# A change to a kernel

A Trainium2 kernel in Tile for eight cores. Each change is traced through the code before it is run; then its result is given, and at the end why.

## The inputs

From the reference program:

~~~python
D_MODEL = 2048
BATCH = 1
SEQ = 256
DEPTH = 2
PLE_DIM = 256
D_FF = 4 * D_MODEL
EPS = 1e-6
SB_HEADS = 8
SB_HEAD_DIM = D_MODEL // (2 * SB_HEADS)
SB_BLOCK = 128
SB_W = SB_HEADS * SB_HEAD_DIM
GLA_HEADS = 8
GLA_DV = D_MODEL // (2 * GLA_HEADS)
GLA_DK = GLA_DV // 2
GLA_GATE_RANK = 16
GLA_TAU = 16.0
GLA_CHUNK = 64
GLA_K = GLA_HEADS * GLA_DK
GLA_V = GLA_HEADS * GLA_DV
AB_SPLITS = [SB_W, 2 * SB_W, 3 * SB_W, 3 * SB_W + GLA_K, 3 * SB_W + 2 * GLA_K,
             3 * SB_W + 2 * GLA_K + GLA_V, 3 * SB_W + 2 * GLA_K + GLA_V + GLA_GATE_RANK]
AB_IN = 3 * SB_W + 2 * GLA_K + 2 * GLA_V + GLA_GATE_RANK
AB_OUT = SB_W + GLA_V
SSD_INNER = 2 * D_MODEL
SSD_HEAD_DIM = 64
SSD_HEADS = SSD_INNER // SSD_HEAD_DIM
SSD_GROUPS = 8
SSD_STATE = 128
SSD_CONV = 4
SSD_CHUNK = 128
SSD_BC = SSD_GROUPS * SSD_STATE
SSD_CONV_DIM = SSD_INNER + 2 * SSD_BC
SSD_IN = SSD_INNER + SSD_CONV_DIM + SSD_HEADS
kernel_name = "hybrid_stickbreak_gla_ssd_block"
F32 = jnp.float32
~~~

The reference program's inputs, by name, type and shape, before any split over the cores:

~~~text
x: bfloat16 [1, 256, 2048]
p: bfloat16 [2, 1, 256, 256]
norm_mix: bfloat16 [2, 2048]
norm_mlp: bfloat16 [2, 2048]
ab_w_in: bfloat16 [1, 2048, 6160]
ab_w_gate_up: bfloat16 [1, 16, 512]
ab_b_gate: bfloat16 [1, 512]
ab_gla_norm: bfloat16 [1, 128]
ab_w_out: bfloat16 [1, 2048, 2048]
ssd_w_in: bfloat16 [1, 2048, 10304]
ssd_conv_w: bfloat16 [1, 4, 6144]
ssd_conv_b: bfloat16 [1, 6144]
ssd_dt_bias: bfloat16 [1, 64]
ssd_a_log: bfloat16 [1, 64]
ssd_d: bfloat16 [1, 64]
ssd_norm: bfloat16 [1, 4096]
ssd_w_out: bfloat16 [1, 4096, 2048]
mlp_w_up: bfloat16 [2, 2048, 8192]
mlp_w_down: bfloat16 [2, 8192, 2048]
ple_w_proj: bfloat16 [2, 256, 2048]
ple_w_gate: bfloat16 [2, 2048, 2048]
final_norm: bfloat16 [2048]
~~~

## The kernel

This version passes the check below. Parts that the changes do not touch are left out, as marked.

~~~python
from contextlib import ExitStack
import concourse.bass as bass
from concourse import mybir
BF = mybir.dt.bfloat16
F32 = mybir.dt.float32
I32 = mybir.dt.int32
AF = mybir.ActivationFunctionType
OP = mybir.AluOpType
AX = mybir.AxisListType
C8 = ("core_a", "core_b", "hbm")
GROUPS = [list(range(8))]
D = 2048
# ... lines 13 to 29 left out
def kernel(tc, ins, outs):
    nc = tc.nc
    V, S, P, T = nc.vector, nc.scalar, nc.gpsimd, nc.tensor
    out = outs[0]
    es = ExitStack()
    with es:
        cp = es.enter_context(tc.tile_pool(name="const", bufs=1))
# ... lines 37 to 40 left out
        pp = es.enter_context(tc.tile_pool(name="psum", bufs=8, space=bass.MemoryType.PSUM))
        def psum(shape, dt=F32):
            return pp.tile(shape, dt, name="ps", tag="ps")
        def bc(ap_, shape):
            return ap_.to_broadcast(shape)
        def rcv_tile(w=256):
            big_ = ap.tile([128, 8 * 258], BF, name="rcv", tag="rcv", bufs=4)
# ... lines 48 to 50 left out
        onesb = cp.tile([128, 128], BF, name="onesb")
        V.memset(onesb[:], 1.0)
        def warm(n):
            ps = psum([128, 4, 128])
            for i in range(n):
                T.matmul(ps[:], lhsT=onesb[:], rhs=bc(onesb[:].unsqueeze(1), [128, 4, 128]), start=True, stop=True)
# ... lines 57 to 75 left out
        def load_blk(shape, tag, src, kstep, cstep, bufs=None, name=None, depth=4, depth2=None):
# ... lines 77 to 82 left out
        def xload(t):
            x_t = ap.tile([128, 8 * 258], BF, name="rcv", tag="rcv", bufs=4)[:, 0:D]
# ... lines 85 to 88 left out
        g0r = cp.tile([32, 128], BF, name="g0r")
# ... lines 90 to 99 left out
        wgu = cp.tile([32, 64], BF, name="wgu")
# ... lines 101 to 107 left out
            sdma(xo_t[:], ins["x"][0, t * 128:(t + 1) * 128, bass.ds(pid * 256, 256)])
            xo.append(xo_t)
        for k in range(0, 16, 8):
            wdma(win[:, k:k + 8, SK:SK + 128], wsrc[:, k:k + 8, bass.ds(pid * 128 + 1024, 128)], 3)
        prm = cp.tile([64, 128], BF, name="prm")
        V.memset(prm[:], 0.0)
        sdma(prm[16:20, :], ins["norm_mlp"].rearrange("l (j p) -> (l j) p", p=128))
        sdma(prm[20:22, :], ins["norm_mix"][1, bass.ds(pid * 256, 256)].rearrange("(j p) -> j p", p=128))
        for k in range(0, 16, 8):
            wdma(win[:, k:k + 8, GO:GO + 128], wsrc[:, k:k + 8, bass.ds(pid * 128 + 5136, 128)], 3)
        sdma(prm[23:27, :], ins["ssd_norm"][0].rearrange("(j p) -> j p", p=128))
        cw = ins["ssd_conv_w"][0]
        for k in range(2):
            sdma(prm[27 + k * 6:31 + k * 6, :], cw[k, bass.ds(pid * 512, 512)].rearrange("(j p) -> j p", p=128))
        for k in range(0, 16, 8):
            wdma(win[:, k:k + 8, SV:SV + 128], wsrc[:, k:k + 8, bass.ds(pid * 128 + 2048, 128)], 3)
        for k in range(2, 4):
            sdma(prm[27 + k * 6:31 + k * 6, :], cw[k, bass.ds(pid * 512, 512)].rearrange("(j p) -> j p", p=128))
        for i in range(2):
            sdma(prm[31 + i:31 + i + 19:6, :], cw[:, bass.ds(pid * 128 + 4096 + 1024 * i, 128)])
        wout = wp.tile([128, 16, 256], BF, name="wout", tag="w8", bufs=4)
        wos = rowsrc(ins["ab_w_out"][0])
        for k in range(0, 8, 4):
            wdma(wout[:, k:k + 4, :], wos[:, k:k + 4, :])
        cbv = ins["ssd_conv_b"][0]
        sdma(prm[51:55, :], cbv[bass.ds(pid * 512, 512)].rearrange("(j p) -> j p", p=128))
        sdma(prm[55:56, :], cbv[bass.ds(pid * 128 + 4096, 128)].rearrange("(j p) -> j p", p=128))
        sdma(prm[56:57, :], cbv[bass.ds(pid * 128 + 5120, 128)].rearrange("(j p) -> j p", p=128))
        for k in range(8, 16, 4):
            wdma(wout[:, k:k + 4, :], wos[:, k:k + 4, :])
        ptw = ap.tile([128, D], BF, name="ptw", tag="payr", bufs=2)
        ptok = ptw[:, 0:1024].rearrange("p (l t c) -> p l t c", l=2, t=2)
        sdma(ptok[:], ins["p"][:, 0].rearrange("l (t q) c -> q l t c", q=128))
        wproj = ptw[:, 1024:2048].rearrange("p (l k c) -> p l k c", l=2, k=2)
        sdma(wproj[:], ins["ple_w_proj"].rearrange("l (k p) c -> p l k c", p=128))
        up = [None, None]
        dn = [None, None]
        wg = [None, None]
        up[0] = wp.tile([128, 16, 1024], BF, name="up", tag="up")
        def load_up0(cs, depth):
            for c in cs:
                for k in range(0, 16, 4):
                    wdma(up[0][:, k:k + 4, c:c + 256], rowsrc(ins["mlp_w_up"][0])[:, k:k + 4, c:c + 256], depth)
        load_up0((0, 256), 4)
        rows_b = cp.tile([128, 24], BF, name="rows_b")
        sdma(rows_b[:, 0:8], ins["ssd_dt_bias"][0].partition_broadcast(128))
        sdma(rows_b[:, 8:16], ins["ssd_a_log"][0].partition_broadcast(128))
        sdma(rows_b[:, 16:24], ins["ssd_d"][0].partition_broadcast(128))
        gfin = cp.tile([128, 256], BF, name="gfin")
        sdma(gfin[:], ins["final_norm"][:].partition_broadcast(128))
        def aff(tile_ap, pattern, cmp, fill, base, cm):
            P.affine_select(out=tile_ap, in_=tile_ap, pattern=pattern, compare_op=cmp, fill=fill, base=base,
                            channel_multiplier=cm)
        identf = cp.tile([128, 128], F32, name="identf")
        P.memset(identf[:], 0.0)
        aff(identf[:], [[-1, 128]], OP.not_equal, 1.0, 0, 1)
        identb = cp.tile([128, 128], BF, name="identb")
        V.tensor_copy(identb[:], identf[:])
        onesf = cp.tile([128, 128], F32, name="onesf")
        V.memset(onesf[:], 1.0)
        neghalf = cp.tile([128, 1], F32, name="neghalf")
        V.memset(neghalf[:], -0.5)
# ... lines 170 to 179 stand in the diff
        V.memset(sgn[0:64, :], 1.0)
        V.memset(sgn[64:128, :], -1.0)
        qsc = cp.tile([128, 1], F32, name="qsc")
        V.memset(qsc[0:64, :], 0.125)
        V.memset(qsc[64:128, :], 1.0)
        ga = a1.tile([32, 256], BF, name="ga", bufs=1)
        V.memset(ga[:], 1.0)
        ke = a1.tile([128, 3, 64], BF, name="ke", bufs=1)
        V.memset(ke[:], 0.0)
        warm(8)
        g0T = cp.tile([128, 32], F32, name="g0T")
        pps = psum([128, 32], BF)
        T.transpose(pps[:, 0:17], g0r[0:17, :], identb[0:17, 0:17])
        V.tensor_copy(g0T[:, 0:17], pps[:, 0:17])
        xT = a1.tile([128, 16, 256], BF, name="xT", bufs=1)
        h = [None, None]
        r0, sss = [], []
        for t in range(2):
            junk = junks[t]
            ss = ap.tile([128, 1], F32, name="ss")
            S.activation(junk[:], xs[t][:], AF.Square, accum_out=ss[:])
            sss.append(ss)
        for t in range(2):
            for q in range(4):
                ps = psum([128, 4, 128], BF)
                for k in range(4):
                    kk = q * 4 + k
                    T.transpose(ps[:, k, :], xs[t][:, kk * 128:(kk + 1) * 128], identb[:])
                if q != 3:
                    V.tensor_tensor(out=xT[:, q * 4:(q + 1) * 4, t * 128:(t + 1) * 128], in0=ps[:],
                                    in1=bc(g0T[:, q * 4:(q + 1) * 4].unsqueeze(2), [128, 4, 128]), op=OP.mult)
                else:
                    for k in range(4):
                        S.activation(xT[:, 12 + k, t * 128:(t + 1) * 128], ps[:, k, :], AF.Copy, scale=g0T[:, 12 + k:13 + k])
        for t in range(2):
            ss = sss[t]
            V.tensor_scalar(out=ss[:], in0=ss[:], scalar1=1.0 / D, scalar2=EPS, op0=OP.mult, op1=OP.add)
            r_ = ap.tile([128, 1], F32, name="r0")
            P.tensor_tensor(out=r_[:], in0=ss[:], in1=neghalf[:], op=OP.pow)
            r0.append(r_)
        big = cp.tile([128, 128], BF, name="big")
        V.tensor_scalar(out=big[:], in0=ge_rc[:], scalar1=1e30, scalar2=None, op0=OP.mult)
        nbig = cp.tile([128, 128], BF, name="nbig")
        V.tensor_scalar(out=nbig[:], in0=ge_rc[:], scalar1=-1e30, scalar2=None, op0=OP.mult)
        lebd = cp.tile([128, 128], F32, name="lebd")
        V.tensor_copy(lebd[:], le_rc[:])
        V.memset(lebd[0:64, 64:128], 0.0)
        gtbd = cp.tile([128, 128], F32, name="gtbd")
        V.tensor_copy(gtbd[:], gt_rc[:])
        V.memset(gtbd[64:128, 0:64], 0.0)
        cumT = cp.tile([128, 128], F32, name="cumT")
        V.tensor_scalar(out=cumT[:], in0=lebd[:], scalar1=-1.0 / 16, scalar2=None, op0=OP.mult)
        sfxT = cp.tile([128, 128], F32, name="sfxT")
        V.tensor_scalar(out=sfxT[:], in0=gtbd[:], scalar1=-1.0 / 16, scalar2=None, op0=OP.mult)
        le8 = cp.tile([128, 128], F32, name="le8")
        V.tensor_scalar(out=le8[:], in0=le_rc[:], scalar1=0.125, scalar2=None, op0=OP.mult)
        turn = {}
        def lane(key, n):
            turn[key] = turn.get(key, -1) + 1
            return f"{key}{turn[key] % n}"
        def gather(t, dst, src):
            with tc.collective(replica_groups=GROUPS, shared_outs=[dst[:]], sems=1, stream=lane(f"m{t}", 4)) as cc:
# ... lines 242 to 254 left out
        def tok_stat(src):
# ... lines 256 to 261 left out
            V.tensor_scalar(out=st[:], in0=ps[:], scalar1=1.0 / D, scalar2=EPS / 8, op0=OP.mult, op1=OP.add)
            return st
        def rsqrt_dg(s):
# ... lines 265 to 267 left out
            V.tensor_scalar(out=y[:].bitcast(I32), in0=s[:].bitcast(I32), scalar1=-0.5, scalar2=1597463007.0, op0=OP.mult, op1=OP.add)
            V.scalar_tensor_tensor(out=u[:], in0=y[:], scalar=s[:], in1=y[:], op0=OP.mult, op1=OP.mult)
            V.scalar_tensor_tensor(out=w[:], in0=u[:], scalar=-10.0 / 3, in1=u[:], op0=OP.add, op1=OP.mult)
            V.scalar_tensor_tensor(out=y[:], in0=w[:], scalar=5.0, in1=y[:], op0=OP.add, op1=OP.mult)
            V.scalar_tensor_tensor(out=u[:], in0=y[:], scalar=s[:], in1=y[:], op0=OP.mult, op1=OP.mult)
            V.scalar_tensor_tensor(out=y[:], in0=u[:], scalar=-64.0 / 3, in1=y[:], op0=OP.add, op1=OP.mult)
# ... lines 274 to 279 left out
        def stat_sum(statg):
            s = ap.tile([128, 1], F32, name="rs_s", bufs=2)
            V.tensor_reduce(out=s[:], in_=statg[:, :, 0], axis=AX.X, op=OP.add)
# ... lines 283 to 319 left out
        for t in range(2):
            T.transpose(psx[0:16, t, :], gl_s[:, t, :], identb[:])
# ... lines 322 to 332 left out
        V.tensor_scalar(out=mm[:], in0=psg[:], scalar1=-40.0, scalar2=None, op0=OP.max)
# ... lines 334 to 350 left out
        V.scalar_tensor_tensor(out=sqT[:], in0=psSQ[:], scalar=sc, in1=rb0[:], op0=OP.mult, op1=OP.mult)
        V.tensor_scalar(out=nsqT[:], in0=sqT[:], scalar1=-1.0, scalar2=None, op0=OP.mult)
# ... lines 353 to 357 left out
        V.scalar_tensor_tensor(out=egr[:], in0=egq[:], scalar=qsc[:], in1=rb0[:], op0=OP.mult, op1=OP.mult)
# ... lines 359 to 361 left out
        V.tensor_tensor(out=qd[:], in0=psq[0:64, :], in1=egr[0:64, :], op=OP.mult)
        ki = a1.tile([64, 256], BF, name="g_ki", bufs=1)
        V.tensor_tensor(out=ki[:], in0=psq[64:128, :], in1=egr[64:128, :], op=OP.mult)
        V.tensor_tensor(out=skT[:], in0=psSK[:], in1=rb0[:], op=OP.mult)
# ... lines 366 to 374 left out
        for i, (q, b) in enumerate(QK):
            T.matmul(zp[:, i, :], lhsT=skT[:, tks[b]], rhs=sqT[:, tks[q]], start=True, stop=(b != q))
            if b == q:
                T.matmul(zp[:, i, :], lhsT=identb[:], rhs=nbig[:], start=False, stop=True)
        sp = a1.tile([128, 3, 128], F32, name="s_sp", bufs=1)
        V.tensor_scalar(out=sp[:], in0=zp[:], scalar1=40.0, scalar2=None, op0=OP.min)
# ... lines 381 to 386 left out
        V.tensor_tensor(out=scT[:], in0=scp[:], in1=bc(lebd[:].unsqueeze(1), V2), op=OP.mult)
        st_b = a1.tile([64, 3, 128], BF, name="g_stb", bufs=1)
        state = None
        for c in range(3):
# ... lines 391 to 393 left out
            else:
                V.scalar_tensor_tensor(out=ns[:], in0=state[:], scalar=egq[0:64, c * 64 + 63:c * 64 + 64],
                                       in1=dst_[0:64, c, :], op0=OP.mult, op1=OP.add)
            S.copy(st_b[:, c, :], ns[:])
            state = ns
        V.tensor_tensor(out=sp[:], in0=zp[:], in1=sp[:], op=OP.max)
# ... lines 400 to 402 left out
        V.tensor_tensor(out=gg[:], in0=psGO[:], in1=rb0[:], op=OP.mult)
        m1 = a1.tile([128, 256], F32, name="go_m", bufs=1)
        V.tensor_scalar(out=m1[:], in0=gg[:], scalar1=-40.0, scalar2=None, op0=OP.max)
# ... lines 406 to 420 left out
        for i, (q, b) in enumerate(QK):
# ... lines 422 to 424 left out
            if b == q:
                T.matmul(cps[:, i, :], lhsT=identb[:], rhs=big[:], start=False, stop=False)
# ... lines 427 to 429 left out
        V.tensor_scalar(out=rr[:], in0=rrp[:], scalar1=1.0 / 128, scalar2=EPS, op0=OP.mult, op1=OP.add)
        S.activation(rr[:], rr[:], AF.Ln)
        S.activation(rr[:], rr[:], AF.Exp, scale=-0.5)
        V.scalar_tensor_tensor(out=m1[:], in0=gg[:], scalar=g0T[:, 16:17], in1=m1[:], op0=OP.mult, op1=OP.mult)
        V.tensor_tensor(out=ogn[:], in0=og[:], in1=rr[:], op=OP.mult)
# ... lines 435 to 462 left out
        prmT = cp.tile([128, 64], F32, name="prmT")
        pps = psum([128, 64], BF)
        T.transpose(pps[:], prm[:], identb[0:64, 0:64])
        V.tensor_copy(prmT[:], pps[:])
        for t in range(2):
            ps = psum([128, 2, 128], BF)
            for j in range(2):
                T.transpose(ps[:, j, :], xo[t][:, j * 128:(j + 1) * 128], identb[:])
# ... lines 471 to 476 left out
        for l in range(2):
            ps = psum([128, 2, 256], BF)
            for t in range(2):
                for k in range(2):
                    T.transpose(ps[:, k, tks[t]], ptok[:, l, t, k * 128:(k + 1) * 128], identb[:])
# ... lines 482 to 484 left out
        hpp = cp.tile([128, 2, 256], F32, name="hpp")
# ... lines 486 to 491 left out
        hppt = cp.tile([128, 2, 256], F32, name="hppt")
# ... lines 493 to 498 left out
        hppg = cp.tile([128, 2, 256], F32, name="hppg")
        for j in range(2):
            V.tensor_scalar(out=hppg[:, j, :], in0=hpp[:, j, :], scalar1=prmT[:, 20 + j:21 + j], scalar2=None, op0=OP.mult)
        def send(t, pay):
            rc = rcv_tile()
            gather(t, rc, pay)
            rcv[t] = rc
# ... lines 506 to 511 left out
        rcv = [None, None]
        stg = [None, None]
        for t in range(2):
# ... lines 515 to 520 left out
            for j in range(2):
                V.scalar_tensor_tensor(out=pay[:, j * 128:(j + 1) * 128], in0=ps[:, j, :], scalar=prmT[:, 16 + j:17 + j],
                                       in1=hgm[t][:, j, :], op0=OP.mult, op1=OP.add)
            send(t, pay)
            hn = ap.tile([128, 2, 128], F32, name="h", tag="h", bufs=4)
            V.tensor_tensor(out=hn[:], in0=ps[:], in1=h[t][:], op=OP.add)
# ... lines 527 to 531 left out
        a2 = es.enter_context(tc.tile_pool(name="ph2", bufs=1, reuse_waits="tile"))
# ... lines 533 to 564 left out
        def up_mm(l, t, b, ms):
            if ms[0] == 0:
                ups[t, b] = psum([128, 4, 128])
            for m in ms:
                mm_ = b * 4 + m
                for k in range(16):
                    T.matmul(ups[t, b][:, m, :], lhsT=up[l][:, k, mm_ * 128:(mm_ + 1) * 128],
                             rhs=rcv[t][:, k // 2, (k % 2) * 128:(k % 2 + 1) * 128], start=(k == 0), stop=(k == 15))
# ... lines 573 to 595 left out
            m = stat_sum(stg[t])
            r = ap.tile([128, 1], F32, name="rs_r", bufs=4)
            V.reciprocal(r[:], m[:])
            return spread_dg(r)
        def r2_mm(t, dg):
            r2[t] = spread_mm(dg)
        def down_all(t, b, ms=(0, 1)):
            if b == 0:
                dps[t] = [psum([128, 128]) for _ in range(2)]
            for m in ms:
                ps = dps[t][m]
                for r in range(8):
                    for q in range(4):
                        T.matmul(ps[:], lhsT=dn[1][:, r * 8 + b * 4 + q, m * 128:(m + 1) * 128],
                                 rhs=segs[t][b][:, r, q * 128:(q + 1) * 128], start=(b == 0 and r == 0 and q == 0),
                                 stop=(b == 1 and r == 7 and q == 3))
        def down_sum(t):
            pay = new_pay()
            ds = ap.tile([128, 2, 128], F32, name="tg", bufs=1)
            for m in range(2):
                V.tensor_tensor(out=ds[:, m, :], in0=dps[t][m][:], in1=r2[t][:], op=OP.mult)
            V.tensor_tensor(out=jf(pay), in0=ds[:], in1=h[t][:], op=OP.add)
            rc = rcv_tile()
            gather(t, rc, pay)
            rcv[t] = rc
            hq_ = ap.tile([128, 2, 128], F32, name="hq")
            V.tensor_tensor(out=hq_[:], in0=ds[:], in1=h[t][:], op=OP.add)
            hq[t] = hq_
        rch, dsh = [None, None], [None, None]
        def down_sum_half(m):
            t = 1
            if m == 0:
                dsh[0] = ap.tile([128, 2, 128], F32, name="tg", bufs=1)
                dsh[1] = new_pay()
                hq[t] = ap.tile([128, 2, 128], F32, name="hq")
                rcv[t] = rcv_tile()
            ds, pay = dsh
            V.tensor_tensor(out=ds[:, m, :], in0=dps[t][m][:], in1=r2[t][:], op=OP.mult)
            V.tensor_tensor(out=pay[:, m * 128:(m + 1) * 128], in0=ds[:, m, :], in1=h[t][:, m, :], op=OP.add)
            gather(t, rcv[t][:, m * 4:m * 4 + 4, :].rearrange("p r f -> p (r f)").rearrange("p (r f) -> p r f", r=8),
                   pay[:, m * 128:(m + 1) * 128])
            V.tensor_tensor(out=hq[t][:, m, :], in0=ds[:, m, :], in1=h[t][:, m, :], op=OP.add)
        def hq_tok(t):
            pst = psum([128, 2, 128])
            for j in range(2):
                T.transpose(pst[:, j, :], hq[t][:, j, :], identf[:])
            hqt = ap.tile([128, 256], F32, name="hqt", tag="h", bufs=4)
            V.tensor_tensor(out=hqt[:], in0=pst[:].rearrange("p j f -> p (j f)"), in1=hppt[:, t, :], op=OP.add)
            hq[t] = hqt
        def mlp_down(l, t, banks):
            if banks[0] == 0:
                payr[t] = ap.tile([128, 8, 256], BF, name="payr", tag="payr", bufs=2)
            pay = payr[t]
            for b in banks:
                ps = psum([128, 4, 128])
                for m in range(4):
                    mm_ = b * 4 + m
                    for k in range(8):
                        T.matmul(ps[:, m, :], lhsT=dn[l][:, k, mm_ * 128:(mm_ + 1) * 128], rhs=act[t][:, k, :],
                                 start=(k == 0), stop=(k == 7))
                V.tensor_tensor(out=pay[:, 2 * b:2 * b + 2, :].rearrange("p s (j f) -> p (s j) f", j=2), in0=ps[:],
                                in1=bc(r2[t][:].unsqueeze(1), [128, 4, 128]), op=OP.mult)
            if banks[-1] == 3:
# ... lines 659 to 664 stand in the diff
                T.matmul(ps[:], lhsT=identb[:], rhs=rcv[t][:, r, :], start=(r == 0), stop=(r == 7))
            pay = ap.tile([128, 258], BF, name="pay", tag="pay", bufs=4)[:, 0:256]
            hv = h[t][:].rearrange("p j f -> p (j f)")
            V.tensor_tensor(out=pay[:], in0=ps[:], in1=hv, op=OP.add)
# ... lines 669 to 674 stand in the diff
            hq[t] = hq_
            hgm[t] = ap.tile([128, 2, 128], F32, name="hgm")
            for j in range(2):
                V.tensor_scalar(out=hgm[t][:, j, :], in0=hq_[:, j, :], scalar1=prmT[:, 20 + j:21 + j], scalar2=None,
                                op0=OP.mult)
        gate_mark = [None]
        def ple_gate(t):
            ps = psum([128, 2, 128])
            for m in range(2):
                for k in range(16):
                    T.matmul(ps[:, m, :], lhsT=wg[0][:, k, m * 128:(m + 1) * 128],
                             rhs=rcv[t][:, k // 2, (k % 2) * 128:(k % 2 + 1) * 128], start=(k == 0), stop=(k == 15))
            th = ap.tile([128, 2, 128], F32, name="th", tag="thrg", bufs=1)
            gate_mark[0] = S.activation(th[:], ps[:], AF.Tanh, scale=0.5)
            pay = new_pay()
            tg = ap.tile([128, 2, 128], F32, name="tg", bufs=1)
            V.tensor_tensor(out=tg[:], in0=th[:], in1=hppg[:, :, tks[t]], op=OP.mult)
            V.tensor_tensor(out=jf(pay[:]), in0=tg[:], in1=hgm[t][:], op=OP.add)
            send(t, pay)
            V.tensor_tensor(out=th[:], in0=th[:], in1=hpp[:, :, tks[t]], op=OP.mult)
            hn = ap.tile([128, 2, 128], F32, name="h", tag="h", bufs=4)
            V.tensor_tensor(out=hn[:], in0=th[:], in1=hq[t][:], op=OP.add)
            h[t] = hn
        warm(3)
        up_mm(0, 0, 0, (0, 1))
        send_stat(1)
        up_mm(0, 0, 0, (2, 3))
        up_ev(0, 0, 0)
        dg0 = r2_dg(0)
        mlp_up(0, 1, 0)
        r2_mm(0, dg0)
        mlp_up(0, 0, 1)
        rowf = cp.tile([128, 24], F32, name="rowf")
        V.tensor_copy(rowf[:], rows_b[:])
        a_neg = cp.tile([128, 8], F32, name="a_neg")
        S.activation(a_neg[:], rowf[:, 8:16], AF.Exp)
        V.tensor_scalar(out=a_neg[:], in0=a_neg[:], scalar1=-1.0, scalar2=None, op0=OP.mult)
        dhalf = cp.tile([128, 8], F32, name="dhalf")
        V.tensor_scalar(out=dhalf[:], in0=rowf[:, 16:24], scalar1=0.5, scalar2=None, op0=OP.mult)
        diag = a2.tile([128, 30, 128], BF, name="diag")
        for i in range(30):
            V.tensor_scalar(out=diag[:, i, :], in0=identb[:], scalar1=prmT[:, 27 + i:28 + i], scalar2=None, op0=OP.mult)
        up_mm(0, 1, 1, (0,))
        mlp_down(0, 0, (0, 1, 2, 3))
        dg1 = r2_dg(1)
        up_mm(0, 1, 1, (1, 2, 3))
# ... lines 721 to 726 stand in the diff
        send_stat(0)
        xcs, dts, das, zss, rhs_ = [None] * 2, [None] * 2, [None] * 2, [None] * 2, [None] * 2
        rst, rbs, xs2s, y2s, yTs = [None] * 2, [None] * 2, [None] * 2, [None] * 2, [None] * 2
        rb_m = [None, None]
        pss_ = [None]
        def fm(t, c0, ps_ap):
            for k in range(16):
                T.matmul(ps_ap, lhsT=ssi[:, k, c0:c0 + 128],
                         rhs=rcv[t][:, k // 2, (k % 2) * 128:(k % 2 + 1) * 128], start=(k == 0), stop=(k == 15))
        def tm(t, rhs, ps_ap):
            for k in range(16):
                T.matmul(ps_ap, lhsT=rcv[t][:, k // 2, (k % 2) * 128:(k % 2 + 1) * 128],
                         rhs=rhs(k), start=(k == 0), stop=(k == 15))
        in_ps = [None, None]
        lws = [None, None]
        def in_x(t):
            psd = psum([128, 512])
            tm(t, lambda k: ssi[:, k, DT:DT + 8], psd[:, 0:8])
            ps = psum([128, 4, 128])
            for i in range(4):
                fm(t, XC + i * 128, ps[:, i, :])
            in_ps[t] = (psd, ps)
        def in_r(t):
            r, dg = rsqrt_dg(stat_sum(stg[t]))
            rst[t] = r
            in_ps[t] += (dg,)
        def in_x2(t):
            psd, ps, dg = in_ps[t]
            r = rst[t]
            rb = spread_mm(dg)
            rbs[t] = rb
            xc = a2.tile([128, 6, 131], BF, name="xc", bufs=2)
            if t == 0:
                V.memset(xc[:, :, 0:3], 0.0)
            V.tensor_tensor(out=xc[:, 0:4, 3:131], in0=ps[:], in1=bc(rb[:].unsqueeze(1), [128, 4, 128]), op=OP.mult)
            xcs[t] = xc
            dx = a2.tile([128, 8], F32, name="dx", bufs=2)
            V.scalar_tensor_tensor(out=dx[:], in0=psd[:, 0:8], scalar=r[:], in1=rowf[:, 0:8], op0=OP.mult, op1=OP.add)
            dts[t] = dx
        def in_dt(t):
            dx = dts[t]
            da_ = a2.tile([128, 8], F32, name="d_abs", bufs=1)
            V.scalar_tensor_tensor(out=da_[:], in0=dx[:], scalar=-1.0, in1=dx[:], op0=OP.mult, op1=OP.max)
            u = a2.tile([128, 8], F32, name="d_u", bufs=1)
            S.activation(u[:], da_[:], AF.Exp, scale=-1.0)
            lw = a2.tile([128, 8], F32, name="d_lw", bufs=1)
            S.activation(lw[:], u[:], AF.Ln, bias=1.0)
            lws[t] = (u, lw)
        def in_dt2(t):
            dx = dts[t]
            u, lw = lws[t]
            w1 = a2.tile([128, 8], F32, name="d_w1", bufs=1)
            V.tensor_scalar(out=w1[:], in0=u[:], scalar1=1.0, scalar2=-1.0, op0=OP.add, op1=OP.add)
            eq = a2.tile([128, 8], F32, name="d_eq", bufs=1)
            V.tensor_scalar(out=eq[:], in0=w1[:], scalar1=0.0, scalar2=None, op0=OP.is_equal)
            V.tensor_tensor(out=w1[:], in0=w1[:], in1=eq[:], op=OP.add)
            rec = a2.tile([128, 8], F32, name="d_rec", bufs=1)
            V.reciprocal(rec[:], w1[:])
            V.tensor_tensor(out=rec[:], in0=rec[:], in1=u[:], op=OP.mult)
            V.tensor_tensor(out=lw[:], in0=lw[:], in1=rec[:], op=OP.mult)
            V.tensor_tensor(out=eq[:], in0=eq[:], in1=u[:], op=OP.mult)
            V.tensor_tensor(out=lw[:], in0=lw[:], in1=eq[:], op=OP.add)
            dt_ = a2.tile([128, 8], F32, name="d_dt", bufs=2)
            V.scalar_tensor_tensor(out=dt_[:], in0=dx[:], scalar=0.0, in1=lw[:], op0=OP.max, op1=OP.add)
            da = a2.tile([128, 8], F32, name="d_da", bufs=2)
            V.tensor_tensor(out=da[:], in0=dt_[:], in1=a_neg[:], op=OP.mult)
            dts[t] = dt_
            das[t] = da
        bcp = [None, None]
        def in_bc(t, between=None):
            ps = psum([128, 2, 128])
            fm(t, BC_, ps[:, 0, :])
            if between is not None:
                between()
            fm(t, CC, ps[:, 1, :])
            bcp[t] = ps
        def in_bc_ev(t):
            xc, rb = xcs[t], rbs[t]
            V.tensor_tensor(out=xc[:, 4:6, 3:131], in0=bcp[t][:], in1=bc(rb[:].unsqueeze(1), [128, 2, 128]), op=OP.mult)
            if t == 1:
                V.tensor_copy(xc[:, :, 0:3], xcs[0][:, :, 128:131])
        pszs = [None, None]
        def in_z(t):
            psz = psum([128, 512])
            tm(t, lambda k: wz[k // 8][:, k % 8, :], psz[:])
            pszs[t] = psz
        def in_z_ev(t):
            psz = pszs[t]
            rh = a2.tile([128, 1], F32, name="rh", bufs=2)
            V.tensor_scalar(out=rh[:], in0=rst[t][:], scalar1=0.5, scalar2=None, op0=OP.mult)
            zt = a2.tile([128, 512], F32, name="zt", tag="f2k", bufs=2)
            S.activation(zt[:], psz[:], AF.Tanh, scale=rh[:])
            zs = a2.tile([128, 512], BF, name="zs", bufs=2)
            V.scalar_tensor_tensor(out=zs[:], in0=zt[:], scalar=1.0, in1=psz[:], op0=OP.add, op1=OP.mult)
            zss[t] = zs
            rhs_[t] = rh
        def conv(t):
            xc = xcs[t]
            xs2 = a2.tile([128, 6, 128], BF, name="xs2", bufs=2)
            for i0, n in ((4, 2), (0, 4)):
                ps = psum([128, 4, 128])
                for i in range(n):
                    for k in range(4):
                        T.matmul(ps[:, i, :], lhsT=diag[:, k * 6 + i0 + i, :], rhs=xc[:, i0 + i, k:k + 128],
                                 start=(k == 0), stop=False)
                    T.matmul(ps[:, i, :], lhsT=diag[:, 24 + i0 + i, :], rhs=onesb[:], start=False, stop=True)
                tn = a2.tile([128, 4, 128], F32, name="c_tn", tag="f2k", bufs=2)
                S.activation(tn[:, 0:n, :], ps[:, 0:n, :], AF.Tanh, scale=0.5)
                V.scalar_tensor_tensor(out=xs2[:, i0:i0 + n, :], in0=tn[:, 0:n, :], scalar=1.0, in1=ps[:, 0:n, :],
# ... lines 836 to 857 stand in the diff
        def ssd_cb(t):
            xs2 = xs2s[t]
            psm = psum([128, 512])
            T.matmul(psm[:, 0:128], lhsT=xs2[:, 4, :], rhs=xs2[:, 5, :], start=True, stop=True)
            pst = psum([128, 4, 128], BF)
            for i in range(4):
                T.transpose(pst[:, i, :], xs2[:, i, :], identb[:])
            xtk = a2.tile([128, 8, 64], BF, name="xtk", bufs=1)
            S.copy(xtk[:].rearrange("p h e -> p (h e)"), pst[:].rearrange("p i f -> p (i f)"))
# ... lines 867 to 873 stand in the diff
        def ssd_cb_ev(t):
            xs2 = xs2s[t]
            psm, xtk, dec = cbp[t]
            cbm = a2.tile([128, 128], BF, name="cbm", bufs=1)
            V.tensor_tensor(out=cbm[:], in0=psm[:, 0:128], in1=le8[:], op=OP.mult)
            cbms[t] = cbm
            xdt = a2.tile([128, 8, 64], BF, name="xdt", bufs=1)
            V.tensor_tensor(out=xdt[:], in0=xtk[:], in1=bc(dts[t][:].unsqueeze(2), [128, 8, 64]), op=OP.mult)
            yd = a2.tile([128, 8, 64], BF, name="yd", bufs=1)
            V.tensor_tensor(out=yd[:], in0=xtk[:], in1=bc(dhalf[:].unsqueeze(2), [128, 8, 64]), op=OP.mult)
            yos = []
            if t == 1:
                pso = psum([128, 8, 64])
                T.matmul(pso[:].rearrange("p h e -> p (h e)"), lhsT=xs2[:, 5, :], rhs=pss_[0][:], start=True, stop=True)
                yo = a2.tile([128, 8, 64], F32, name="yo", tag="f2k", bufs=2)
                V.tensor_tensor(out=yo[:], in0=pso[:], in1=bc(dec[:].unsqueeze(2), [128, 8, 64]), op=OP.mult)
                ydo = a2.tile([128, 8, 64], BF, name="ydo", tag="xtk", bufs=1)
                V.tensor_tensor(out=ydo[:], in0=yd[:], in1=yo[:], op=OP.add)
                yd = ydo
            else:
                xdd = a2.tile([128, 8, 64], BF, name="xdd", tag="xdd", bufs=1)
                V.tensor_tensor(out=xdd[:], in0=xdt[:], in1=bc(dec[:].unsqueeze(2), [128, 8, 64]), op=OP.mult)
                pss_[0] = xdd
            cbs[t] = (xdt, yd)
        def ssd_ee(t):
            ee = ees[t]
            V.tensor_tensor(out=ee[:], in0=ee[:], in1=bc(cbms[t][:].unsqueeze(1), [128, 8, 128]), op=OP.mult)
        def ssd_ym(t):
            xdt, yd = cbs[t]
            ee = ees[t]
            psy = psum([128, 8, 64])
            for hh in range(8):
                T.matmul(psy[:, hh, :], lhsT=ee[:, hh, :], rhs=xdt[:, hh, :], start=True, stop=False)
                T.matmul(psy[:, hh, :], lhsT=identb[:], rhs=yd[:, hh, :], start=False, stop=True)
            y2 = a2.tile([128, 512], BF, name="y2", bufs=1)
            V.scalar_tensor_tensor(out=y2[:], in0=psy[:].rearrange("p h e -> p (h e)"), scalar=rhs_[t][:], in1=zss[t][:],
                                   op0=OP.mult, op1=OP.mult)
            y2s[t] = y2
        def ssd_yf(t):
            y2 = y2s[t]
            psT = psum([128, 4, 128], BF)
            for i in range(4):
                T.transpose(psT[:, i, :], y2[:, i * 128:(i + 1) * 128], identb[:])
            yT = a2.tile([128, 4, 128], BF, name="yT", tag="xtk", bufs=1)
            V.tensor_tensor(out=yT[:], in0=psT[:], in1=bc(prmT[:, 23:27].unsqueeze(2), [128, 4, 128]), op=OP.mult)
            yTs[t] = yT
            sy = ap.tile([128, 1], F32, name="st", bufs=4)
            jy = psum([128, 512])
            S.activation(jy[:], y2[:], AF.Square, scale=1.0 / 64, accum_out=sy[:])
            stg[t] = gather_stat(t, sy)
        def ssd_state():
            psb = psum([128, 128], BF)
# ... lines 926 to 931 stand in the diff
            S.activation(prev[:], pss[:], AF.Copy, scale=0.125)
            pss_[0] = prev
        def ssd_out(t, mid):
            yT = yTs[t]
            pay = ap.tile([128, 8, 256], BF, name="payr", tag="payr", bufs=2)
            for b in range(4):
                ps = psum([128, 4, 128])
                for m in range(4):
                    mm_ = b * 4 + m
                    for k in range(4):
# ... lines 942 to 948 stand in the diff
                if b == 1:
                    mid()
            rc = rcv_tile()
            a2a(t, rc, pay)
            rcv[t] = rc
        rgs, pdg = [None, None], [None, None]
        def ssd_pre(t):
            m = stat_sum(stg[t])
            V.tensor_scalar(out=m[:], in0=m[:], scalar1=EPS, scalar2=None, op0=OP.add)
            _, pdg[t] = rsqrt_dg(m)
        def ssd_pre2(t):
            rb = spread_mm(pdg[t])
            rb_m[t] = rb
            rg = ap.tile([128, 2, 128], F32, name="rg", tag="thrg", bufs=1)
            hgm[t] = ap.tile([128, 2, 128], F32, name="hgm")
            for j in range(2):
                g = prmT[:, 18 + j:19 + j]
                V.tensor_scalar(out=rg[:, j, :], in0=rb[:], scalar1=g, scalar2=None, op0=OP.mult)
                V.tensor_scalar(out=hgm[t][:, j, :], in0=h[t][:, j, :], scalar1=g, scalar2=None, op0=OP.mult)
# ... lines 968 to 976 stand in the diff
            V.tensor_tensor(out=jf(pay[:]), in0=tg[:], in1=hgm[t][:], op=OP.add)
            send(t, pay)
            hn = ap.tile([128, 2, 128], F32, name="h", tag="h", bufs=4)
            V.tensor_tensor(out=hn[:], in0=ps[:], in1=bc(rb[:].unsqueeze(1), [128, 2, 128]), op=OP.mult)
            V.tensor_tensor(out=hn[:], in0=hn[:], in1=h[t][:], op=OP.add)
            h[t] = hn
        in_x(0)
        in_r(0)
        mlp_sum(0, 1)
# ... lines 986 to 995 stand in the diff
        w = wp.tile([128, 64, 256], BF, name="dn", tag="dn")
        src = rowsrc(ins["mlp_w_down"][1, :, bass.ds(pid * 256, 256)])
        for b in range(2):
            for r in range(8):
# ... lines 1000 to 1022 stand in the diff
        ssd_sum(0)
        in_dt2(1)
        seg_dm(1)
        ssd_cb(1)
        in_z(1)
# ... lines 1028 to 1035 stand in the diff
        ssd_ym(1)
        up_mm(1, 0, 0, (2, 3))
        ssd_yf(1)
        up_ev(1, 0, 0)
        up_mm(1, 0, 1, (0,))
        ssd_out(1, lambda: ssd_pre(1))
        send_stat(0)
        up_mm(1, 0, 1, (1, 2))
        ssd_pre2(1)
        up_mm(1, 0, 1, (3,))
        up_ev(1, 0, 1)
        ssd_sum(1)
        dg0 = r2_dg(0)
        down_all(0, 0)
        r2_mm(0, dg0)
        down_all(0, 1)
        down_sum(0)
        send_stat(1)
        mlp_up(1, 1, 0)
        hq_tok(0)
        dg1 = r2_dg(1)
        mlp_up(1, 1, 1)
        r2_mm(1, dg1)
        down_all(1, 0)
        down_all(1, 1, (0,))
        down_sum_half(0)
        down_all(1, 1, (1,))
        down_sum_half(1)
        def ple_last(t):
            ps = psum([128, 256])
            for k in range(16):
                T.matmul(ps[:], lhsT=rcv[t][:, k // 2, (k % 2) * 128:(k % 2 + 1) * 128], rhs=wg[1][:, k, :],
                         start=(k == 0), stop=(k == 15))
            th = ap.tile([128, 256], F32, name="th", tag="thrg", bufs=1)
            S.activation(th[:], ps[:], AF.Tanh, scale=0.5)
            V.tensor_tensor(out=th[:], in0=th[:], in1=hppt[:, t, :], op=OP.mult)
            hn = ap.tile([128, 256], F32, name="hn", tag="h", bufs=4)
            V.tensor_tensor(out=hn[:], in0=th[:], in1=hq[t][:], op=OP.add)
            pay = ap.tile([128, 129], F32, name="payf", tag="pay", bufs=4)
            jy = ap.tile([128, 258], BF, name="pay", tag="pay", bufs=4)[:, 0:256]
            S.activation(jy[:], hn[:], AF.Square, accum_out=pay[:, 128:129])
            V.tensor_tensor(out=pay[:, 0:128].bitcast(BF), in0=hn[:], in1=gfin[:], op=OP.mult)
            rc = ap.tile([128, 8, 129], F32, name="rcf", tag="rcv", bufs=4)
            gather(t, rc, pay)
            return rc
        def finish(t, rc):
            s = ap.tile([128, 1], F32, name="rs_s", bufs=2)
            V.tensor_reduce(out=s[:], in_=rc[:, :, 128], axis=AX.X, op=OP.add)
            V.tensor_scalar(out=s[:], in0=s[:], scalar1=1.0 / D, scalar2=EPS, op0=OP.mult, op1=OP.add)
            r = ap.tile([128, 1], F32, name="rs_r", bufs=4)
            P.tensor_tensor(out=r[:], in0=s[:], in1=neghalf[:], op=OP.pow)
            o = ap.tile([128, 8, 256], BF, name="o", tag="payr", bufs=2)
            for q in range(2):
                V.tensor_scalar(out=o[:, q * 4:q * 4 + 4, :], in0=rc[:, q * 4:q * 4 + 4, 0:128].bitcast(BF), scalar1=r[:], scalar2=None,
                                op0=OP.mult)
                nc.sync.dma_start(out=out[0, t * 128:(t + 1) * 128, q * 1024:(q + 1) * 1024],
                                  in_=o[:, q * 4:q * 4 + 4, :].rearrange("p r f -> p (r f)"))
        def last_parts():
            t = 1
            rc = []
            lhs = lambda k: rcv[t][:, (k % 2) * 4 + k // 4, ((k // 2) % 2) * 128:((k // 2) % 2 + 1) * 128]
            pss = [psum([128, 128]) for _ in range(2)]
            for k in range(0, 16, 2):
                for n in range(2):
                    T.matmul(pss[n][:], lhsT=lhs(k), rhs=wg[1][:, k, n * 128:(n + 1) * 128], start=(k == 0), stop=False)
            for n in range(2):
# ... lines 1102 to 1105 left out
                th = ap.tile([128, 128], F32, name="th2", tag=("thrg", "tg")[n], bufs=1)
# ... lines 1107 to 1109 left out
                V.tensor_tensor(out=hn[:], in0=th[:], in1=hq[t][:, cs], op=OP.add)
# ... lines 1111 to 1114 left out
                r = ap.tile([128, 8, 65], F32, name="rch", tag="rcv", bufs=4)
# ... lines 1116 to 1118 left out
        def finish_parts(rc):
# ... lines 1120 to 1122 left out
            V.tensor_reduce(out=s[:], in_=rc[0][:, :, 64], axis=AX.X, op=OP.add)
            V.tensor_reduce(out=s2[:], in_=rc[1][:, :, 64], axis=AX.X, op=OP.add)
            V.tensor_tensor(out=s[:], in0=s[:], in1=s2[:], op=OP.add)
            V.tensor_scalar(out=s[:], in0=s[:], scalar1=1.0 / D, scalar2=EPS, op0=OP.mult, op1=OP.add)
# ... lines 1127 to 1140 left out
~~~

## The check

Each version is built for the chip and then run in the instruction-level simulator with its race detector on. The run must end, and the outputs must be finite and agree with the reference within bounds. A version can fail by a data race, a semaphore race, a deadlock, NaN or inf, wrong values, a read of memory that it has not written, or a refusal by the build. The simulator fills memory that was never written with NaN and refuses most reads of bytes that still belong to an earlier tile. Tile gives a tile its slot at its first write; tiles of one tag take their slots in the order in which the code first writes them, while other ready work may be reordered; a deadlock over slots is found when the kernel is built.

## Change 1, to the kernel above

~~~diff
--- before.py
+++ after.py
@@ -170,10 +170,10 @@
         ge_rc = cp.tile([128, 128], F32, name="ge_rc")
         P.memset(ge_rc[:], 1.0)
         aff(ge_rc[:], [[-1, 128]], OP.is_ge, 0.0, 0, 1)
-        le_rc = cp.tile([128, 128], F32, name="le_rc")
+        le_rc = cp.tile([128, 128], BF, name="le_rc")
         P.memset(le_rc[:], 1.0)
         aff(le_rc[:], [[1, 128]], OP.is_ge, 0.0, 0, -1)
-        gt_rc = cp.tile([128, 128], F32, name="gt_rc")
+        gt_rc = cp.tile([128, 128], BF, name="gt_rc")
         P.memset(gt_rc[:], 1.0)
         aff(gt_rc[:], [[-1, 128]], OP.is_gt, 0.0, 0, 1)
         sgn = cp.tile([128, 1], F32, name="sgn")
@@ -659,6 +659,7 @@
                 rc = rcv_tile()
                 a2a(t, rc, pay)
                 rcv[t] = rc
+        sps = [None, None]
         def mlp_sum(l, t):
             ps = psum([128, 256])
             for r in range(8):
@@ -669,6 +670,10 @@
             rc = rcv_tile()
             gather(t, rc, pay)
             rcv[t] = rc
+            sps[t] = ps
+        def mlp_sum2(t):
+            ps = sps[t]
+            hv = h[t][:].rearrange("p j f -> p (j f)")
             hq_ = ap.tile([128, 2, 128], F32, name="hq")
             V.tensor_tensor(out=hq_[:].rearrange("p j f -> p (j f)"), in0=ps[:], in1=hv, op=OP.add)
             V.tensor_tensor(out=hq_[:], in0=hq_[:], in1=hpp[:, :, tks[t]], op=OP.add)
@@ -721,6 +726,7 @@
         up_ev(0, 1, 1)
         r2_mm(1, dg1)
         mlp_sum(0, 0)
+        mlp_sum2(0)
         mlp_down(0, 1, (0, 1))
         ple_gate(0)
         mlp_down(0, 1, (2, 3))
@@ -836,22 +842,28 @@
                                        op0=OP.add, op1=OP.mult)
             xs2s[t] = xs2
         ees, cbs = [None, None], [None, None]
-        dms = [None, None]
+        dms, dhs = [None, None], [None, None]
         def seg_dm(t):
             da = das[t]
             dms[t] = []
+            dh = a2.tile([128, 2, 8], BF, name="dh", bufs=1)
+            V.tensor_copy(dh[:, 0, :], da[:])
+            V.tensor_tensor(out=dh[:, 1, :], in0=da[:], in1=dh[:, 0, :], op=OP.subtract)
             for b in range(2):
-                dm = a2.tile([128, 4, 128], F32, name="dm", tag="f2k", bufs=2)
-                V.tensor_tensor(out=dm[:], in0=bc(gt_rc[:].unsqueeze(1), [128, 4, 128]),
-                                in1=bc(da[:, b * 4:b * 4 + 4].unsqueeze(2), [128, 4, 128]), op=OP.mult)
+                dm = a2.tile([128, 2, 4, 128], BF, name="dm", tag="f2k", bufs=2)
+                for p in range(2):
+                    V.tensor_tensor(out=dm[:, p], in0=bc(gt_rc[:].unsqueeze(1), [128, 4, 128]),
+                                    in1=bc(dh[:, p, b * 4:b * 4 + 4].unsqueeze(2), [128, 4, 128]), op=OP.mult)
                 dms[t].append(dm)
+            dhs[t] = dh
         def seg_mm(t):
             ee = a2.tile([128, 8, 128], BF, name="ee", bufs=1)
             for b in range(2):
                 dm = dms[t][b]
                 ps = psum([128, 4, 128])
                 for i in range(4):
-                    T.matmul(ps[:, i, :], lhsT=dm[:, i, :], rhs=le_rc[:], start=True, stop=True)
+                    for p in range(2):
+                        T.matmul(ps[:, i, :], lhsT=dm[:, p, i, :], rhs=le_rc[:], start=(p == 0), stop=(p == 1))
                 S.activation(ee[:, b * 4:b * 4 + 4, :], ps[:], AF.Exp)
             ees[t] = ee
         cbp, cbms = [None, None], [None, None]
@@ -867,7 +879,8 @@
             cbp[t] = (psm, xtk)
         def ssd_dec(t):
             psd = psum([128, 8])
-            T.matmul(psd[:], lhsT=(gt_rc if t == 0 else le_rc)[:], rhs=das[t][:], start=True, stop=True)
+            for p in range(2):
+                T.matmul(psd[:], lhsT=(gt_rc if t == 0 else le_rc)[:], rhs=dhs[t][:, p, :], start=(p == 0), stop=(p == 1))
             dec = a2.tile([128, 8], F32, name="dec", bufs=1)
             S.activation(dec[:], psd[:], AF.Exp)
             cbp[t] += (dec,)
@@ -926,6 +939,8 @@
             T.transpose(psb[:], xs2s[0][:, 4, :], identb[:])
             btk = a2.tile([128, 128], BF, name="btk", bufs=1)
             S.copy(btk[:], psb[:])
+            return btk
+        def ssd_state2(btk):
             pss = psum([128, 512])
             T.matmul(pss[:], lhsT=btk[:], rhs=pss_[0][:].rearrange("p h e -> p (h e)"), start=True, stop=True)
             prev = a2.tile([128, 512], BF, name="prev", tag="xdd", bufs=1)
@@ -942,7 +957,7 @@
                         T.matmul(ps[:, m, :], lhsT=wso[k // 2][:, k % 2, mm_ * 128:(mm_ + 1) * 128], rhs=yT[:, k, :],
                                  start=(k == 0), stop=(k == 3))
                 dst = pay[:, 2 * b:2 * b + 2, :].rearrange("p s (j f) -> p (s j) f", j=2)
-                if b % 2 == 0:
+                if b != 1:
                     S.copy(dst, ps[:])
                 else:
                     V.tensor_copy(dst, ps[:])
@@ -968,9 +983,13 @@
             rgs[t] = rg
         def ssd_sum(t):
             rb = rb_m[t]
-            ps = psum([128, 2, 128])
-            for r in range(8):
-                T.matmul(ps[:].rearrange("p j f -> p (j f)"), lhsT=identb[:], rhs=rcv[t][:, r, :], start=(r == 0), stop=(r == 7))
+            if t == 0:
+                ps = psum([128, 2, 128])
+                for r in range(8):
+                    T.matmul(ps[:].rearrange("p j f -> p (j f)"), lhsT=identb[:], rhs=rcv[t][:, r, :], start=(r == 0), stop=(r == 7))
+            else:
+                ps = psum([128, 2, 128])
+                V.tensor_reduce(out=ps[:].rearrange("p j f -> p (j f)"), in_=rcv[t].rearrange("p r f -> p f r"), axis=AX.X, op=OP.add)
             pay = new_pay()
             tg = ap.tile([128, 2, 128], F32, name="tg", bufs=1)
             V.tensor_tensor(out=tg[:], in0=ps[:], in1=rgs[t][:], op=OP.mult)
@@ -986,10 +1005,12 @@
         in_x2(0)
         in_bc(0)
         in_bc_ev(0)
+        in_dt(0)
+        mlp_sum2(1)
+        in_dt2(0)
         conv(0)
+        seg_dm(0)
         ple_gate(1)
-        in_dt(0)
-        in_dt2(0)
         gate_on[0] = gate_mark[0]
         load_wso()
         up[1] = load_blk([128, 16, 1024], "up", rowsrc(ins["mlp_w_up"][1]), 4, 256, depth=3)
@@ -1000,23 +1021,23 @@
                 k = r * 8 + b * 4
                 wdma(w[:, k:k + 4, :], src[:, k:k + 4, :], 3)
         dn[1] = w
-        seg_dm(0)
         ssd_cb(0)
         in_z(0)
         send_stat(1)
         ssd_dec(0)
         ssd_cb_ev(0)
         seg_mm(0)
+        ssd_ee(0)
         in_z_ev(0)
-        ssd_ee(0)
         in_x(1)
         in_r(1)
         ssd_ym(0)
         in_bc(1, between=lambda: ssd_yf(0))
         in_x2(1)
         in_bc_ev(1)
+        btk = ssd_state()
         ssd_out(0, lambda: ssd_pre(0))
-        ssd_state()
+        ssd_state2(btk)
         conv(1)
         ssd_pre2(0)
         in_dt(1)
@@ -1028,8 +1049,8 @@
         ssd_dec(1)
         ssd_cb_ev(1)
         seg_mm(1)
+        ssd_ee(1)
         in_z_ev(1)
-        ssd_ee(1)
         gx[0] = wp.tile([128, 3, 2 * D], BF, name="gx", tag="W1")
         wg[1] = load_blk([128, 16, 256], "w8", rowsrc(ins["ple_w_gate"][1]), 4, 256, bufs=4, name="wg", depth=2)
         up_mm(1, 0, 0, (0, 1))
~~~

### Trace

1. Hunks in the diff's order.
 - `le_rc` and `gt_rc` go from F32 to BF in pool `const`.
 - `mlp_sum` is split: `sps[t]` keeps its PSUM tile, and `mlp_sum2(t)` makes `hq` and `hgm`.
 - `mlp_sum2(0)` is called directly after `mlp_sum(0, 0)`.
 - `seg_dm` adds `dh` [128,2,8] BF with bufs=1; `dm` becomes [128,2,4,128] BF under `f2k`. `seg_mm` uses two matmuls per column group.
 - `ssd_dec` uses two matmuls on `dhs[t]`.
 - `ssd_state` is split, with `btk` passed to `ssd_state2`.
 - In `ssd_out`, bank 3's evacuation moves from V to S.
 - `ssd_sum(1)` replaces eight identity matmuls by a V `tensor_reduce` into PSUM.
 - Calls move: `in_dt(0)`, `mlp_sum2(1)`, `in_dt2(0)`, `seg_dm(0)`, `ssd_ee` and `ssd_state`.

2. Masks. Does a 16-bit mask lose anything? The values are 0.0 and 1.0, exact in bf16. The printed readers are `V.tensor_copy(lebd[:], le_rc[:])`, `V.tensor_copy(gtbd[:], gt_rc[:])`, the `le8` scaling, `seg_dm`, `seg_mm` and `ssd_dec`. The first three write F32 tiles from a bf16 input, and VectorE converts internally to fp32. `big` and `nbig` read `ge_rc`, which stays F32. Could a left-out line use either mask beside an F32 matmul operand? Lines 422 to 424 are left out, so that cannot be read. The printed readers are consistent.

3. Operand types in the new matmuls. `seg_mm` has `lhsT=dm[:, p, i, :]` BF and `rhs=le_rc[:]` BF. `ssd_dec` has a BF mask against `dhs[t][:, p, :]` BF. Both pairs match, and both outputs are F32 PSUM. `dm[:, p]` on a four-dimensional tile is [128,4,128], matching both broadcasts.

4. Accumulation. In `seg_mm`, i=0: p=0 starts, p=1 stops; then i=1 starts in the same bank. By the Trainium skill's PSUM page a starting matmul clears the written-bits of the whole bank in its quadrants, but not the data. Is i=0 damaged? Its p=1 matmul has already been issued, and PSUM writes land in issue order, so no open group remains. The same holds at i=3. `psd` has a single group of two. Closed.

5. Precision. `dh[:, 0]` is `da` rounded to bf16; `dh[:, 1]` is the remainder, again rounded. The pair keeps about 16 significant bits or more. The product with 0 or 1 is exact, so `dm` adds no error, and PSUM sums in fp32. For a segment sum of magnitude 50 the absolute error is about 1e-3 or less, under what the bf16 `ee` already rounds. The original sum is high plus low, so nothing is counted twice. `ssd_dec(0)` keeps `gt_rc` and `ssd_dec(1)` keeps `le_rc`.

6. Slots of `f2k`, bufs=2. `dm` takes 2·4·128·2 = 2048 bytes, as the former 4·128·4. First trip: `conv(0)` writes two `c_tn`, both consumed by the V step after each; `seg_dm(0)` takes two; `seg_mm(0)` reads them; `in_z_ev(0)` then takes one. Is there a taker between `seg_dm(0)` and `seg_mm(0)`? `ple_gate(1)` uses `thrg` and `tg`, and `ssd_cb_ev(0)` takes the else branch without `yo`. None.
 Second trip: `seg_dm(1)` holds both slots, and `ssd_cb_ev(1)` wants `yo` under `f2k` before `seg_mm(1)` in code order. Does this lock? `yo` waits for the first `dm`'s matmuls. Those need `dm`, written already, `le_rc`, and a PSUM bank; none depends on `yo`. TensorE has only the `pso` matmul before them, which reads `xs2` and `pss_[0]`. The `Exp` into `ee` on S needs no `yo` either. So `yo` gets its slot once `seg_mm(1)`, b=0, is done. No cycle.

7. `dh`, bufs=1. `seg_dm(0)` writes it; `ssd_dec(0)` reads it last; `seg_dm(1)` is later in the code, and `ssd_dec(1)` follows that. The write of `dh(1)` waits only on work already issued. Each plane is written before any read of it. It adds 32 bytes plus padding in `ph2`, while the masks give back 2·256 = 512 bytes in `const`; growth is small.

8. `mlp_sum2`. Does `h[1]` or `ps` change before the delayed call? Between `mlp_sum(0, 1)` and `mlp_sum2(1)` stand `in_x2(0)`, `in_bc(0)`, `in_bc_ev(0)` and `in_dt(0)`; none assigns `h[1]`. `ple_gate(1)`, which reads `hgm[1]` and `hq[1]` and replaces `h[1]`, comes afterwards. `mlp_sum` still has its own `hv` for `pay`, and `mlp_sum2` redefines it. First writes of `hq` and `hgm` still go t=0 then t=1.
 Banks: `in_x(0)` holds two, `mlp_sum` one, `in_bc` one, and the unprinted `spread_mm` perhaps one: about five of eight. The V reads that free `sps[1]` wait on nothing later in the code. Closed.

9. Moved `in_dt` chain. `in_dt(0)` reads `dts[0]`, set by `in_x2(0)`; `in_dt2(0)` sets `das[0]`; `seg_dm(0)` follows. The single-buffer `d_*` tiles are next written for t=1, far later. `gate_on[0] = gate_mark[0]` still follows `ple_gate(1)`. Good.

10. `ssd_state`. `btk` is made from `xs2s[0]`, written in `conv(0)`; `xs2` has two slots, and `conv(1)` takes the other. `ssd_state2(btk)` reads `pss_[0]`, which `ssd_cb_ev(0)` set to `xdd`. `prev` shares tag `xdd`, bufs=1: its write follows the matmul that reads `xdd`, through `pss`, so the release precedes the write. `ssd_cb_ev(1)` reads `prev` afterwards. `btk` is held across `ssd_out(0)` in a slot no other printed tile uses.

11. `ssd_ee` before `in_z_ev`. `ssd_ee(t)` needs `ees[t]` from `seg_mm(t)` and `cbms[t]` from `ssd_cb_ev(t)`; both precede it. `zss` and `rhs_` from `in_z_ev(t)` are read first in `ssd_ym(t)`, later. `psz` waits longer. No name is early.

12. `ssd_out`. `b != 1` gives S banks 0, 2 and 3, V bank 1. Each bank's destination is still `pay[:, 2 * b:2 * b + 2, :]`, written once. Both engines may read PSUM.

13. `ssd_sum(1)`. Is a reduction into PSUM legal? `ps` is F32, and the PSUM page lets VectorE write four-byte dtypes there. The input is SBUF only. The view "p f r" of [128,8,256] has the partition in dim 0, then steps 1 and 256 inside the partition; axis X sums r = 0..7 for each of 256 f. Output f is j·128+f', matching `ps[:].rearrange("p j f -> p (j f)")`. f=0 sums elements 0,256,...,1792; f=255 ends at 2047, inside the tile. The VectorE page gives fp32 arithmetic, so the sum of eight agrees with the identity matmuls up to rounding.
 `rcv[t].rearrange` lacks `[:]`: `rcv_tile` allocates [128, 8·258] yet readers index [:, r, :] with 256 columns, so it must return a reshaped view; its return line is left out.
 Its writer is the `a2a` of `ssd_out(1)`, which Tile tracks as it does for the V reduction in `finish`. The next readers of `ps` are V instructions, a read after write on the same engine; the skill says the pipeline drain does not make this safe, but Tile emits the semaphore. No written-bit matters, since no matmul accumulates into this tile.

14. Weighing. No step left a fault standing. The riskiest new access is the strided `tensor_reduce` of `rcv[1]` into PSUM, closed by the F32 `ps = psum([128, 2, 128])` and the in-row bounds. The residual risk is a left-out use of `le_rc` or `gt_rc` with an F32 partner, or the build's view of an unprinted helper. The forecast is a pass.

Verdict before the run: it passes the check (chance of passing: 85 in 100).

### Result

The version passed the check.

## Why change 1 passed

A near version deadlocked:

~~~text
concourse.bass_interp.DeadlockException: Deadlock detected!
Tile dsum_2692 (needed by I-2693, InstTensorReduce from kernel.py::992) is waiting for a slot of tag 'thrg' of pool 'act' (bufs=1); all of that tag's slots are held by rg_2663.
If the tiles on a line above must be live at the same time, raise bufs= for their tag or give some of them another tag.
Core 0, ins I-2696, InstTensorTensor from kernel.py::995 deadlocked waiting for instruction I-2693, InstTensorReduce from kernel.py::992 to complete in instruction I-2696
Core 0, ins I-2697, InstTensorTensor from kernel.py::996 deadlocked waiting for instruction I-2696, InstTensorTensor from kernel.py::995 to complete in instruction I-2697
[cut]
~~~

From that version to this one:

~~~diff
--- before.py
+++ after.py
@@ -989,5 +989,5 @@
                     T.matmul(ps[:].rearrange("p j f -> p (j f)"), lhsT=identb[:], rhs=rcv[t][:, r, :], start=(r == 0), stop=(r == 7))
             else:
-                ps = ap.tile([128, 2, 128], F32, name="dsum", tag="thrg", bufs=1)
+                ps = psum([128, 2, 128])
                 V.tensor_reduce(out=ps[:].rearrange("p j f -> p (j f)"), in_=rcv[t].rearrange("p r f -> p f r"), axis=AX.X, op=OP.add)
             pay = new_pay()
~~~

The riskiest place is the tile that receives the new reduction in `ssd_sum(1)`: `ps = psum([128, 2, 128])`. It needs a slot while `rgs[1]` is still alive, because `V.tensor_tensor(out=tg[:], in0=ps[:], in1=rgs[t][:], op=OP.mult)` reads both.

`ssd_pre2` allocates that `rg` with `tag="thrg", bufs=1`. The near version put the sum under the same tag, as `dsum`. Its message says `dsum_2692`, needed by the `InstTensorReduce`, waits for a slot of `thrg`, all held by `rg_2663`. The slot is released only after rg's last reader. The only printed reader is the `tg` multiply, three lines below the reduction: I-2696, the `InstTensorTensor` of line 995. That instruction waits for I-2693. With one slot the circle cannot open. This rule comes from the message and the tag lines.

In the passing version the sum sits in the pool `psum`, tag `ps`, eight slots, which `rg` does not use. The operand is legal: the PSUM page lets VectorE write four-byte dtypes there, the tile is F32, and the reduction's only tensor input is `rcv[t]`, a tile of the `rcv` tag in the same pool `act` as `thrg`. The `tg` multiply takes just one PSUM input, since `rg` is in `act`. The `hn` multiply pairs `ps` with `rb` from the unprinted `spread_mm`, as it did before the change, when `ps` was a PSUM tile too.

On a chip. No chip run of this version is shown, and a pass in the simulator leaves that open.

The trace in hindsight. The forecast was right. Step 13 closed the legality, indices and dtype of the new reduction. It did not ask which slot the result occupies beside `rg`, the point on which the near version fell; steps 6, 7, 8 and 10 made that kind of check for other tiles only.

Step 10 is false in "in a slot no other printed tile uses" only if another printed `btk` tag exists; none does, so it stands. 

Step 13 rested on the left-out return of `rcv_tile`, and step 2 on left-out readers of the masks; the pass settles both for the simulator. Step 8 guessed one bank for `spread_mm`; the build finding no slot deadlock settles that the banks sufficed.

To carry over. When a change moves a result into a new tile, check that its tag's slots are not all held by a tile whose last reader also needs that result.
